# A change to a kernel

A Trainium2 kernel in Tile. Each change is traced through the code before it is run; then its result is given, and at the end why.

## The inputs

From the reference program:

~~~python
D_MODEL = 1024
BATCH = 1
SEQ = 512
DEPTH = 1
CHUNK = 64
EPS = 1e-6
POOL_WINDOWS = (2, 4, 8, 16)
POOL_WIDTH = D_MODEL
POOL_GROUP = POOL_WIDTH // len(POOL_WINDOWS)
LRU_WIDTH = D_MODEL
LRU_BLOCKS = 16
LRU_BLOCK = LRU_WIDTH // LRU_BLOCKS
CONV_WIDTH = 4
LRU_C = 8.0
SB_HEADS = 8
SB_HEAD_DIM = 128
SB_WIDTH = SB_HEADS * SB_HEAD_DIM
Q_BLOCK = 128
N_BRANCH = 3
IN_COLS = POOL_WIDTH + LRU_WIDTH + 3 * SB_WIDTH + N_BRANCH * D_MODEL
D_FF = ((8 * D_MODEL + 3 * 256 - 1) // (3 * 256)) * 256
kernel_name = "hybrid_pool_rglru_stickbreak_block"
_drawn_inputs = setup_inputs
def setup_inputs(seed: int = 0) -> dict:
    key = jax.random.key(seed)
    ks = jax.random.split(key, 24)
    f32 = jnp.float32
    nrm = lambda k, shape, s: jax.random.normal(k, shape, f32) * s
    u = jax.random.uniform(ks[13], (DEPTH, LRU_WIDTH), f32, minval=0.9, maxval=0.999)
    p = u ** (1.0 / LRU_C)
    lru_lambda = jnp.log(p) - jnp.log1p(-p)
    return {
        "x": nrm(ks[0], (BATCH, SEQ, D_MODEL), 1.0),
        "norm_mix": 1.0 + nrm(ks[1], (DEPTH, D_MODEL), 0.02),
        "w_in": nrm(ks[2], (DEPTH, D_MODEL, IN_COLS), D_MODEL ** -0.5),
        "b_gate": nrm(ks[3], (DEPTH, N_BRANCH * D_MODEL), 0.01),
        "w_pool": nrm(ks[4], (DEPTH, len(POOL_WINDOWS), POOL_GROUP, POOL_GROUP), POOL_GROUP ** -0.5),
        "pool_scale": 1.0 + nrm(ks[5], (DEPTH, POOL_WIDTH), 0.1),
        "conv_w": nrm(ks[6], (DEPTH, CONV_WIDTH, LRU_WIDTH), CONV_WIDTH ** -0.5),
        "conv_b": nrm(ks[7], (DEPTH, LRU_WIDTH), 0.01),
        "w_rg": nrm(ks[8], (DEPTH, LRU_BLOCKS, LRU_BLOCK, LRU_BLOCK), LRU_BLOCK ** -0.5),
        "b_rg": nrm(ks[9], (DEPTH, LRU_WIDTH), 0.01),
        "w_ig": nrm(ks[10], (DEPTH, LRU_BLOCKS, LRU_BLOCK, LRU_BLOCK), LRU_BLOCK ** -0.5),
        "b_ig": nrm(ks[11], (DEPTH, LRU_WIDTH), 0.01),
        "lru_lambda": lru_lambda,
        "q_norm": 1.0 + nrm(ks[14], (DEPTH, SB_HEAD_DIM), 0.02),
        "k_norm": 1.0 + nrm(ks[15], (DEPTH, SB_HEAD_DIM), 0.02),
        "w_branch": nrm(ks[16], (DEPTH, N_BRANCH, D_MODEL, D_MODEL), D_MODEL ** -0.5),
        "w_out": nrm(ks[17], (DEPTH, D_MODEL, D_MODEL), D_MODEL ** -0.5),
        "norm_ffn": 1.0 + nrm(ks[18], (DEPTH, D_MODEL), 0.02),
        "w_ffn_gate": nrm(ks[19], (DEPTH, D_MODEL, D_FF), D_MODEL ** -0.5),
        "w_ffn_up": nrm(ks[20], (DEPTH, D_MODEL, D_FF), D_MODEL ** -0.5),
        "w_ffn_down": nrm(ks[21], (DEPTH, D_FF, D_MODEL), D_FF ** -0.5),
    }
def setup_inputs(seed=0):
    import zlib
    import numpy as np
    out = dict(_drawn_inputs(seed))
    spreads = {}
    factors = {'norm_mix': 3.849,
     'b_gate': 8.0,
     'b_rg': 56.405,
     'b_ig': 48.043,
     'q_norm': 8.0,
     'k_norm': 8.0,
     'norm_ffn': 4.571,
     'conv_b': 6.204}
    for name, (base, spread) in spreads.items():
        noise = np.random.default_rng([zlib.crc32(name.encode()), seed]).standard_normal(out[name].shape)
        drawn = base * np.exp(spread * noise) if base else spread * noise
        out[name] = __import__('jax').numpy.asarray(drawn.astype(out[name].dtype))
    for name, factor in factors.items():
        out[name] = (out[name] * factor).astype(out[name].dtype)
    return out
~~~

## The kernel

This version passes the check below.

~~~python
from contextlib import ExitStack
import concourse.bass as bass
import concourse.tile as tile
from concourse import mybir
from concourse.masks import make_identity
from concourse._compat import with_exitstack
F32 = mybir.dt.float32
F32R = mybir.dt.float32r
BF16 = mybir.dt.bfloat16
AF = mybir.ActivationFunctionType
ALU = mybir.AluOpType
AX = mybir.AxisListType
PSUM = bass.MemoryType.PSUM
P = 128
S = 512
D = 1024
KT = D // P
NS = S // P
DFF = 2816
NF = DFF // P
EPS = 1e-6
HD = 128
QSCALE = float(HD) ** -0.5
NEG = -1.0e30
VEC_SIZES = [
    ("norm_mix", 8), ("b_gate", 24), ("pool_scale", 8), ("conv_w", 32), ("conv_b", 8),
    ("b_rg", 8), ("b_ig", 8), ("lru_lambda", 8), ("q_norm", 1), ("k_norm", 1), ("norm_ffn", 8),
]
VOFF = {}
_o = 0
for _n, _s in VEC_SIZES:
    VOFF[_n] = _o
    _o += _s
NV = _o
ZSEG = {3: (0, 512), 0: (512, 128), 2: (640, 384), 1: (1024, 256)}
ZW = 1280
WTSEG = {0: (0, 0, 4), 1: (512, 1, 3), 3: (896, 2, 2), 2: (1152, 2, 2)}
WTW = 1408
@with_exitstack
def layer_kernel(ctx: ExitStack, tc: tile.TileContext, x, xt, vecs, w_in, w_pool, w_rg, w_ig,
                 w_branch, w_out, w_fg, w_fu, w_fd, out):
    nc = tc.nc
    act = nc.scalar.activation
    dve = nc.vector
    cst = ctx.enter_context(tc.tile_pool(name="cst", bufs=1))
    wp = ctx.enter_context(tc.tile_pool(name="wp", bufs=3))
    mp = ctx.enter_context(tc.tile_pool(name="mp", bufs=8))
    specs = []
    def cols(ap, k0, nk, c0, nc_):
        return ap[k0 * P:(k0 + nk) * P, c0:c0 + nc_].rearrange("(k p) c -> p k c", p=P)
    def add_chunk256(key, ap, c0):
        specs.append((key + (0,), cols(ap, 0, 4, c0, 256), 4, 256))
        specs.append((key + (1,), cols(ap, 4, 4, c0, 256), 4, 256))
    def add_qkv(g):
        for t in range(3):
            add_chunk256(("qkv", g, t), w_in, 2048 + t * 1024 + g * 256)
    def add_gate(br, c):
        add_chunk256(("gate", br, c), w_in, 5120 + br * 1024 + c * 256)
    def add_branch(br, c):
        add_chunk256(("br", br, c), w_branch[br], c * 256)
    def add_pool(g):
        add_chunk256(("pool", g), w_in, g * 256)
    def add_lru(c):
        add_chunk256(("lru", c), w_in, 1024 + c * 256)
    add_pool(0)
    add_pool(1)
    add_gate(0, 0)
    add_pool(2)
    add_gate(0, 1)
    add_pool(3)
    add_gate(0, 2)
    add_lru(0)
    add_branch(0, 0)
    add_gate(0, 3)
    for c in range(1, 4):
        add_lru(c)
        add_branch(0, c)
    add_qkv(0)
    for c in range(2):
        add_gate(1, c)
        add_branch(1, c)
    add_qkv(1)
    for c in range(2, 4):
        add_gate(1, c)
        add_branch(1, c)
    add_qkv(2)
    add_gate(2, 0)
    add_qkv(3)
    for c in range(1, 4):
        add_gate(2, c)
    for c in range(4):
        add_branch(2, c)
    for c in range(NF // 2):
        add_chunk256(("fg", c), w_fg, c * 256)
        add_chunk256(("fu", c), w_fu, c * 256)
    for e in range(2):
        for k in range(NF // 2):
            specs.append((("fd", e, k), cols(w_fd, 2 * k, 2, e * 512, 512), 2, 512))
    ready = {}
    state = {"i": 0}
    def load_split(src, shape, name, hl_alloc, dma_only=False):
        raw = wp.tile(shape, F32, tag="raw", name="raw" + name)
        nc.sync.dma_start(raw, src)
        hi, lo = hl_alloc(name)
        def split():
            act(hi, raw, AF.Copy)
            dve.tensor_tensor(lo, raw, hi.bitcast(F32), ALU.subtract)
        if dma_only:
            return hi, lo, split
        split()
        return hi, lo
    def emit_next():
        i = state["i"]
        if i >= len(specs):
            return
        key, src, a, b = specs[i]
        state["i"] = i + 1
        ready[key] = load_split(src, [P, a, b], str(i), lambda n: (
            wp.tile([P, a, b], F32R, tag="whi", name="whi" + n),
            wp.tile([P, a, b], F32R, tag="wlo", name="wlo" + n)))
    def weights(*key):
        while key not in ready:
            emit_next()
        while len(ready) < 3 and state["i"] < len(specs):
            emit_next()
        return ready.pop(key)
    def mm3(ps, lh, ll, rh, rl, start, stop):
        nc.tensor.matmul(ps, lh, rh, start=start, stop=False)
        nc.tensor.matmul(ps, lh, rl, start=False, stop=False)
        nc.tensor.matmul(ps, ll, rh, start=False, stop=stop)
    vt = cst.tile([P, NV], F32, tag="vt", name="vt")
    nc.sync.dma_start(vt, vecs)
    def vcol(name, i=0):
        o = VOFF[name] + i
        return vt[:, o:o + 1]
    idn = cst.tile([P, P], F32, tag="idn", name="idn")
    make_identity(nc, idn)
    ones = cst.tile([P, P], F32, tag="ones", name="ones")
    nc.gpsimd.memset(ones, 1.0)
    def rsqrt(y, ms, n, sfx):
        t = cst.tile([P, n], F32, tag="rsq" + sfx, name="rsq" + sfx)
        act(t, ms, AF.Ln)
        act(t, t, AF.Exp, scale=-0.5)
        dve.tensor_tensor(y, t, t, ALU.mult)
        dve.tensor_tensor(y, y, ms, ALU.mult)
        dve.tensor_scalar(y, y, -0.5, 1.5, ALU.mult, ALU.add)
        dve.tensor_tensor(y, y, t, ALU.mult)
    merged = []
    sp = ctx.enter_context(tc.tile_pool(name="sp", bufs=52))
    pmm = ctx.enter_context(tc.tile_pool(name="pmm", bufs=3, space=PSUM))
    def slot(name, dt=F32):
        return sp.tile([P, S], dt, tag="s", name=name)
    def slot_r(name):
        return slot(name, F32R)
    def split_hl(src, nm):
        h = slot_r(nm + "h")
        l = slot_r(nm + "l")
        act(h, src, AF.Copy)
        dve.tensor_tensor(l, src, h.bitcast(F32), ALU.subtract)
        return h, l
    bg = []
    def tick(n=1):
        for _ in range(n):
            if bg:
                bg.pop(0)()
    def chan_chunk(key, rhs, nticks=0):
        pss = [pmm.tile([P, S], F32, tag="mm", name="ps_" + "_".join(map(str, key)) + f"_{j}")
               for j in range(2)]
        for half in range(2):
            wh, wl = weights(*key, half)
            for j in range(2):
                for kk in range(4):
                    k = 4 * half + kk
                    cs = slice(j * P, (j + 1) * P)
                    mm3(pss[j], wh[:, kk, cs], wl[:, kk, cs], rhs[k][0], rhs[k][1],
                        k == 0, k == KT - 1)
                tick(nticks)
        return pss
    def merge(br, c, pss, gts):
        for j in range(2):
            if br == 0:
                m = mp.tile([P, S], F32, tag="m", name=f"m{c}{j}")
                dve.tensor_tensor(m, pss[j], gts[j], ALU.mult)
                merged.append(m)
            else:
                m = merged[2 * c + j]
                dve.tensor_tensor(gts[j], pss[j], gts[j], ALU.mult)
                dve.tensor_tensor(m, m, gts[j], ALU.add)
    with ExitStack() as mix:
        ap1 = mix.enter_context(tc.tile_pool(name="ap1", bufs=1))
        pz = mix.enter_context(tc.tile_pool(name="pz", bufs=1, space=PSUM))
        paux = mix.enter_context(tc.tile_pool(name="paux", bufs=2, space=PSUM))
        xta = ap1.tile([P, 4, S], F32, tag="qk", name="xta", bufs=1)
        xtb = [ap1.tile([P, 2, S], F32, tag="A", name=f"xtb{i}", bufs=2) for i in range(2)]
        xts = [xta[:, k, :] for k in range(4)] + [xtb[k // 2][:, k % 2, :] for k in range(4)]
        def load_xt(k):
            nc.sync.dma_start(xts[k], xt[k * P:(k + 1) * P, :])
        ht = []
        def make_h(k):
            hh = slot_r(f"hh{k}")
            hl = slot_r(f"hl{k}")
            gcol = vcol("norm_mix", k)
            act(hh, xts[k], AF.Copy, scale=gcol)
            dve.scalar_tensor_tensor(hl, xts[k], gcol, hh.bitcast(F32), ALU.mult, ALU.subtract)
            ht.append((hh, hl))
        emit_next()
        for k in range(4):
            load_xt(k)
            make_h(k)
        emit_next()
        for k in range(4, KT):
            load_xt(k)
            make_h(k)
        emit_next()
        idb = cst.tile([P, P], BF16, tag="idb", name="idb")
        make_identity(nc, idb)
        mask = cst.tile([P, P], BF16, tag="mask", name="mask")
        nc.gpsimd.memset(mask, 0.0)
        nc.gpsimd.affine_select(out=mask, in_=mask, compare_op=ALU.is_gt, fill=NEG, base=0,
                                pattern=[[-1, P]], channel_multiplier=1)
        invpos = cst.tile([P, 16], F32, tag="invpos", name="invpos")
        for i in range(16):
            nc.gpsimd.memset(invpos[:, i:i + 1], 1.0 / (i + 1))
        wth = ap1.tile([P, WTW], F32R, tag="wth", name="wth")
        wtl = ap1.tile([P, WTW], F32R, tag="wtl", name="wtl")
        zpad = slice(WTSEG[3][0], WTSEG[3][0] + P)
        nc.gpsimd.memset(wth[:, zpad].bitcast(F32), 0.0)
        nc.gpsimd.memset(wtl[:, zpad].bitcast(F32), 0.0)
        rx16 = cst.tile([P, 16], F32, tag="rx16", name="rx16")
        rx2 = cst.tile([P, 16], F32, tag="rx2", name="rx2")
        rx = cst.tile([P, NS], F32, tag="rx", name="rx")
        rb = ap1.tile([P, S], F32, tag="rb", name="rb")
        def input_rms():
            ssq = cst.tile([P, NS], F32, tag="ssqa", name="ssqa")
            ms = cst.tile([P, NS], F32, tag="msa", name="msa")
            xa = ap1.tile([P, 2, D], F32, tag="qk", name="xa", bufs=1)
            xb = [ap1.tile([P, D], F32, tag="A", name=f"xb{i}", bufs=2) for i in range(2)]
            for s, t in enumerate([xa[:, 0, :], xa[:, 1, :], xb[0], xb[1]]):
                nc.sync.dma_start(t, x[s * P:(s + 1) * P, :])
                act(t, t, AF.Square, accum_out=ssq[:, s:s + 1])
            dve.tensor_scalar(ms, ssq, 1.0 / D, EPS, ALU.mult, ALU.add)
            rsqrt(rx, ms, NS, "a")
            ps = paux.tile([P, S], F32, tag="aux", name="rbps")
            for s in range(NS):
                dg = slot(f"dg{s}")
                dve.tensor_scalar(dg[:, 0:P], idn, rx[:, s:s + 1], None, ALU.mult)
                nc.tensor.matmul(ps[:, s * P:(s + 1) * P], ones, dg[:, 0:P], start=True, stop=True)
            dve.tensor_copy(rb, ps)
            for t in range(2):
                for j in range(2):
                    dve.tensor_copy(rx16.rearrange("p (t s j) -> p t s j", t=2, j=2)[:, t, :, j], rx)
            dve.tensor_tensor(rx2, rx16, rx16, ALU.mult)
            dve.tensor_scalar(rx2, rx2, 1.0 / HD, None, ALU.mult)
        qg = cst.tile([P, 1], F32, tag="qg", name="qg")
        dve.tensor_scalar(qg, vcol("q_norm"), QSCALE, None, ALU.mult)
        lam = vt[:, VOFF["lru_lambda"]:VOFF["lru_lambda"] + 8]
        lt = [cst.tile([P, 8], F32, tag=f"lt{i}", name=f"lt{i}") for i in range(5)]
        nlam, eb, ex, s2, acc = lt
        dve.tensor_scalar(nlam, lam, -1.0, None, ALU.mult)
        dve.tensor_tensor(ex, nlam, lam, ALU.min)
        nc.gpsimd.memset(eb, 2.718281828459045)
        nc.gpsimd.tensor_tensor(ex, eb, ex, ALU.pow)
        dve.tensor_scalar(s2, ex, 2.0, None, ALU.add)
        dve.reciprocal(s2, s2)
        dve.tensor_tensor(ex, ex, s2, ALU.mult)
        dve.tensor_tensor(s2, ex, ex, ALU.mult)
        dve.tensor_scalar(acc, s2, 1.0 / 17, 1.0 / 15, ALU.mult, ALU.add)
        for n in (13, 11, 9, 7, 5, 3, 1):
            dve.tensor_tensor(acc, acc, s2, ALU.mult)
            dve.tensor_scalar(acc, acc, 1.0 / n, None, ALU.add)
        dve.tensor_tensor(acc, acc, ex, ALU.mult)
        dve.tensor_scalar(nlam, nlam, 0.0, 0.5, ALU.max, ALU.mult)
        dve.tensor_tensor(acc, acc, nlam, ALU.add)
        cpos = cst.tile([P, 8], F32, tag="cpos", name="cpos")
        cneg = cst.tile([P, 8], F32, tag="cneg", name="cneg")
        dve.tensor_scalar(cpos, acc, 8.0, None, ALU.mult)
        dve.tensor_scalar(cneg, acc, -16.0, None, ALU.mult)
        def tok_chunk(key, nticks=0):
            pss = [pmm.tile([P, 2, 256], F32, tag="mm", name="ps_" + "_".join(map(str, key)) + f"_{j}")
                   for j in range(2)]
            for half in range(2):
                wh, wl = weights(*key, half)
                for h in range(2):
                    for s in (2 * h, 2 * h + 1):
                        ts_ = slice(s * P, (s + 1) * P)
                        for kk in range(4):
                            k = 4 * half + kk
                            mm3(pss[h][:, s % 2, :], ht[k][0][:, ts_], ht[k][1][:, ts_],
                                wh[:, kk, :], wl[:, kk, :], k == 0 and s % 2 == 0,
                                k == KT - 1 and s % 2 == 1)
                    tick(nticks)
            return pss
        ypool = []
        pool_p = {}
        pool_w = {}
        def load_pool_weights(h):
            raw = wp.tile([P, 4, 256], F32, tag="raw", name=f"rawp{h}")
            nc.sync.dma_start(raw, w_pool[2 * h:2 * h + 2].rearrange("g (k p) c -> p (g k) c", p=P))
            hi = ap1.tile([P, 4, 256], F32R, tag="lhr", name=f"wph{h}", bufs=1)
            lo = ap1.tile([P, 4, 256], F32R, tag="llr", name=f"wpl{h}", bufs=1)
            act(hi, raw, AF.Copy)
            dve.tensor_tensor(lo, raw, hi.bitcast(F32), ALU.subtract)
            pool_w[h] = (hi, lo)
        def evac_u(ps, name):
            u = slot(name)
            act(u, ps, AF.Copy)
            return u
        def pool_mean(g, j, u):
            w = 2 << g
            dve.tensor_tensor(u, u, rb, ALU.mult)
            prev, sh = u, 1
            while sh < w:
                nxt = slot(f"pw{g}{j}{sh}")
                dve.tensor_copy(nxt[:, 0:sh], prev[:, 0:sh])
                dve.tensor_tensor(nxt[:, sh:], prev[:, sh:], prev[:, 0:S - sh], ALU.add)
                prev = nxt
                sh *= 2
            dve.scalar_tensor_tensor(prev[:, 0:w - 1], prev[:, 0:w - 1], float(w),
                                     invpos[:, 0:w - 1], ALU.mult, ALU.mult)
            dve.scalar_tensor_tensor(u, prev, 1.0 / w, u, ALU.mult, ALU.subtract)
            ph = slot_r(f"ph{g}{j}")
            pl = slot_r(f"pl{g}{j}")
            act(ph, u, AF.Copy)
            dve.tensor_tensor(pl, u, ph.bitcast(F32), ALU.subtract)
            pool_p.setdefault(g, []).append((ph, pl))
        def pool_back(g, j):
            wh, wl = pool_w[g // 2]
            hl = pool_p[g]
            ps = paux.tile([P, S], F32, tag="aux", name=f"pps{g}{j}")
            for kk in range(2):
                k = 2 * (g % 2) + kk
                cs = slice(j * P, (j + 1) * P)
                mm3(ps, wh[:, k, cs], wl[:, k, cs], hl[kk][0], hl[kk][1], kk == 0, kk == 1)
            yh = slot_r(f"yph{g}{j}")
            yl = slot_r(f"ypl{g}{j}")
            sc = vcol("pool_scale", 2 * g + j)
            act(yh, ps, AF.Copy, scale=sc)
            dve.scalar_tensor_tensor(yl, ps, sc, yh.bitcast(F32), ALU.mult, ALU.subtract)
            ypool.append((yh, yl))
        def pool_chunk(g):
            pss = chan_chunk(("pool", g), ht, 1)
            us = [evac_u(pss[j], f"up{g}{j}") for j in range(2)]
            for j in range(2):
                bg.append(lambda j=j, u=us[j]: pool_mean(g, j, u))
            for j in range(2):
                bg.append(lambda j=j: pool_back(g, j))
        def gate_evac(br, c, pss):
            gts = []
            for j in range(2):
                gt = slot(f"gt{br}{c}{j}")
                dve.tensor_tensor(gt, pss[j], rb, ALU.mult)
                act(gt, gt, AF.Sigmoid, bias=vcol("b_gate", 8 * br + 2 * c + j))
                gts.append(gt)
            return gts
        lw = []
        def load_lru_weights():
            for nm, src in (("r", w_rg), ("i", w_ig)):
                raw = wp.tile([P, 8, P], F32, tag="raw", name="rawl" + nm)
                nc.gpsimd.memset(raw, 0.0)
                bd = src.rearrange("(t two) i j -> two i t j", two=2)
                for two in range(2):
                    q = slice(64 * two, 64 * two + 64)
                    nc.sync.dma_start(raw[q, :, q], bd[two])
                hi = ap1.tile([P, 8, P], F32R, tag="lh" + nm, name="lh" + nm)
                lo = ap1.tile([P, 8, P], F32R, tag="ll" + nm, name="ll" + nm)
                act(hi, raw, AF.Copy)
                dve.tensor_tensor(lo, raw, hi.bitcast(F32), ALU.subtract)
                lw.append((hi, lo))
        lru = {}
        def lru_conv(ct, u):
            dve.tensor_tensor(u, u, rb, ALU.mult)
            xc = slot(f"xc{ct}")
            dve.tensor_scalar(xc, u, vcol("conv_w", 24 + ct), vcol("conv_b", ct), ALU.mult, ALU.add)
            for d in range(1, 4):
                dve.scalar_tensor_tensor(xc[:, d:], u[:, 0:S - d], vcol("conv_w", 8 * (3 - d) + ct),
                                         xc[:, d:], ALU.mult, ALU.add)
            xh = slot_r(f"xch{ct}")
            xl = slot_r(f"xcl{ct}")
            act(xh, xc, AF.Copy)
            dve.tensor_tensor(xl, xc, xh.bitcast(F32), ALU.subtract)
            lru[ct] = [xc, xh, xl]
        def lru_gates(ct):
            xc, xh, xl = lru[ct]
            res = []
            for (hi, lo), bn, nm in ((lw[0], "b_rg", "r"), (lw[1], "b_ig", "i")):
                ps = paux.tile([P, S], F32, tag="aux", name=f"lg{nm}{ct}")
                mm3(ps, hi[:, ct, :], lo[:, ct, :], xh, xl, True, True)
                t = slot(f"lt{nm}{ct}")
                act(t, ps, AF.Sigmoid, bias=vcol(bn, ct))
                res.append(t)
            r, ig = res
            dve.tensor_tensor(ig, ig, xc, ALU.mult)
            lru[ct] = [r, ig]
        def lru_tanh(cts):
            for ct in cts:
                t = slot(f"th{ct}")
                act(t, lru[ct][0], AF.Tanh, scale=cpos[:, ct:ct + 1])
                lru[ct].append(t)
        def lru_exp(cts):
            for ct in cts:
                r = lru[ct][0]
                act(r, r, AF.Exp, scale=cneg[:, ct:ct + 1])
        def lru_sqrt(cts):
            for ct in cts:
                s_ = slot(f"sq{ct}")
                act(s_, lru[ct][2], AF.Sqrt)
                lru[ct].append(s_)
        ylru = {}
        def lru_scan(ct):
            e, ix, t, s_ = lru.pop(ct)
            dve.scalar_tensor_tensor(t, e, 1.0, t, ALU.add, ALU.mult)
            dve.tensor_scalar(t, t, -1.0, 1.0, ALU.mult, ALU.add)
            dve.scalar_tensor_tensor(s_, t, 1.0, s_, ALU.add, ALU.mult)
            dve.tensor_tensor(s_, s_, ix, ALU.mult)
            h = slot(f"h{ct}")
            dve.tensor_tensor_scan(h, t, s_, 0.0, ALU.mult, ALU.add)
            ylru[ct] = h
        def lru_chunk(c):
            pss = chan_chunk(("lru", c), ht, 1)
            for j in range(2):
                u = evac_u(pss[j], f"lu{c}{j}")
                bg.append(lambda ct=2 * c + j, u=u: lru_conv(ct, u))
            for j in range(2):
                bg.append(lambda ct=2 * c + j: lru_gates(ct))
            cts = (2 * c, 2 * c + 1)
            for f in (lru_tanh, lru_exp, lru_sqrt):
                bg.append(lambda f=f: f(cts))
            for ct in cts:
                bg.append(lambda ct=ct: lru_scan(ct))
        g0 = {}
        def gate0(c):
            g0[c] = gate_evac(0, c, chan_chunk(("gate", 0, c), ht, 1))
        def branch0(c):
            merge(0, c, chan_chunk(("br", 0, c), ypool, 1), g0.pop(c))
        pool_chunk(0)
        load_pool_weights(0)
        input_rms()
        pool_chunk(1)
        gate0(0)
        bg.append(lambda: load_pool_weights(1))
        pool_chunk(2)
        gate0(1)
        pool_chunk(3)
        bg.append(load_lru_weights)
        gate0(2)
        lru_chunk(0)
        branch0(0)
        gate0(3)
        for c in range(1, 4):
            lru_chunk(c)
            branch0(c)
        ysb = {}
        ysb_hl = {}
        def qkv_group(g, nticks):
            qk = ap1.tile([P, 2, NS, 256], F32, tag="qk", name=f"qk{g}", bufs=1)
            ssq = ap1.tile([P, 16], F32, tag="assq", name=f"assq{g}", bufs=2)
            rs = ap1.tile([P, 16], F32, tag="ars", name=f"ars{g}", bufs=2)
            for t in range(2):
                pss = tok_chunk(("qkv", g, t), nticks)
                for h in range(2):
                    act(qk[:, t, 2 * h:2 * h + 2, :], pss[h], AF.Copy)
                    sq = slot(f"sq{g}{t}{h}")
                    act(sq, pss[h].rearrange("p a b -> p (a b)"), AF.Square)
                    dve.tensor_reduce(ssq[:, 8 * t + 4 * h:8 * t + 4 * h + 4],
                                      sq.rearrange("p (a b) -> p a b", b=HD), AX.X, ALU.add)
            dve.tensor_tensor(ssq, ssq, rx2, ALU.mult)
            dve.tensor_scalar(ssq, ssq, EPS, None, ALU.add)
            rsqrt(rs, ssq, 16, f"q{g}")
            dve.tensor_tensor(rs, rs, rx16, ALU.mult)
            pss = tok_chunk(("qkv", g, 2), nticks)
            v = []
            for h in range(2):
                vh = slot_r(f"v{g}{h}h")
                vl = slot_r(f"v{g}{h}l")
                for i in range(2):
                    rc = rx[:, 2 * h + i:2 * h + i + 1]
                    c = slice(256 * i, 256 * i + 256)
                    act(vh[:, c], pss[h][:, i, :], AF.Copy, scale=rc)
                    dve.scalar_tensor_tensor(vl[:, c], pss[h][:, i, :], rc, vh[:, c].bitcast(F32),
                                             ALU.mult, ALU.subtract)
                v.append((vh, vl))
            return qk, v, rs
        def head_tasks(g, j, qk, v, rs):
            h = 2 * g + j
            st = {}
            def scale():
                for t in range(2):
                    blk = qk[:, t, :, j * HD:(j + 1) * HD]
                    r = rs.rearrange("p (t s j) -> p t s j", t=2, j=2)[:, t, :, j:j + 1]
                    dve.tensor_tensor(blk, blk, r.to_broadcast([P, NS, HD]), ALU.mult)
            def trans():
                for t, gcol in ((0, qg), (1, vcol("k_norm"))):
                    pt = paux.tile([P, S], F32, tag="aux", name=f"pq{h}{t}")
                    for s in range(NS):
                        nc.tensor.transpose(pt[:, s * P:(s + 1) * P],
                                            qk[:, t, s, j * HD:(j + 1) * HD], idn)
                    a = slot_r(f"qkh{h}{t}")
                    b = slot_r(f"qkl{h}{t}")
                    act(a, pt, AF.Copy, scale=gcol)
                    dve.scalar_tensor_tensor(b, pt, gcol, a.bitcast(F32), ALU.mult, ALU.subtract)
                    st[t] = (a, b)
            def scores():
                z = pz.tile([P, 1536], F32, tag="z", name=f"z{h}")
                qh, ql = st[0]
                kh, kl = st[1]
                for i in (3, 0, 2, 1):
                    c0, n = ZSEG[i]
                    ii = slice(i * P, (i + 1) * P)
                    w = max(n, 256)
                    mm3(z[:, c0:c0 + w], qh[:, ii], ql[:, ii], kh[:, 0:w], kl[:, 0:w], True, False)
                    nc.tensor.matmul(z[:, c0 + n - P:c0 + n], idb, mask, start=False, stop=True)
                A = ap1.tile([P, ZW], F32, tag="A", name=f"A{h}", bufs=2)
                zz = z[:, 0:ZW]
                act(A, zz, AF.Abs)
                act(A, A, AF.Exp, scale=-1.0)
                act(A, A, AF.Ln, bias=1.0)
                dve.scalar_tensor_tensor(A, zz, 0.0, A, ALU.max, ALU.add)
                for c0, n in ZSEG.values():
                    seg = A[:, c0:c0 + n][:, ::-1]
                    dve.tensor_tensor_scan(seg, ones[:, 0:1].to_broadcast([P, n]), seg, 0.0,
                                           ALU.mult, ALU.add)
                dve.tensor_tensor(A, zz, A, ALU.subtract)
                st["A"] = A
            def expw():
                A = st["A"]
                act(A, A, AF.Exp)
            def wtrans():
                A = st["A"]
                for c0, blocks in ((0, [(i, 0) for i in range(4)]),
                                   (512, [(i, 1) for i in range(1, 4)]),
                                   (1024, [(3, 3), (2, 2), (3, 2)])):
                    pt = paux.tile([P, S], F32, tag="aux", name=f"pw{h}_{c0}")
                    for n, (i, k) in enumerate(blocks):
                        zc = ZSEG[i][0] + k * P
                        nc.tensor.transpose(pt[:, n * P:(n + 1) * P], A[:, zc:zc + P], idn)
                    n = len(blocks) * P
                    act(wth[:, c0:c0 + n], pt[:, 0:n], AF.Copy)
                    dve.tensor_tensor(wtl[:, c0:c0 + n], pt[:, 0:n], wth[:, c0:c0 + n].bitcast(F32),
                                      ALU.subtract)
            def yout():
                ps = paux.tile([P, S], F32, tag="aux", name=f"py{h}")
                for n, k in enumerate((0, 1, 2, 3)):
                    c0, q0, nq = WTSEG[k]
                    vh, vl = v[k // 2]
                    vs = slice((k % 2) * 256 + j * HD, (k % 2) * 256 + (j + 1) * HD)
                    ws = slice(c0, c0 + nq * P)
                    mm3(ps[:, q0 * P:], vh[:, vs], vl[:, vs], wth[:, ws], wtl[:, ws], n == 0, n == 3)
                if g < 2:
                    y = slot(f"ysb{h}")
                    dve.tensor_copy(y, ps)
                    ysb[h] = y
                else:
                    ysb_hl[h] = split_hl(ps, f"ys{h}")
            return scale, trans, scores, expw, wtrans, yout
        def queue_attention(g, *qkv):
            a, b = head_tasks(g, 0, *qkv), head_tasks(g, 1, *qkv)
            nop = lambda: None
            bg.extend([a[0], a[1], b[0], a[2], b[1], nop, nop, a[3], nop, a[4], b[2], a[5],
                       nop, nop, b[3], nop, b[4], nop, b[5]])
        def gate_branch(br, cs):
            for c in cs:
                gts = gate_evac(br, c, chan_chunk(("gate", br, c), ht, 1))
                merge(br, c, chan_chunk(("br", br, c), ylru_hl, 1), gts)
        queue_attention(0, *qkv_group(0, 1))
        ylru_hl = [split_hl(ylru.pop(ct), f"yl{ct}") for ct in range(KT)]
        gate_branch(1, (0, 1))
        queue_attention(1, *qkv_group(1, 1))
        gate_branch(1, (2, 3))
        queue_attention(2, *qkv_group(2, 1))
        def gate2(c, n=1):
            return gate_evac(2, c, chan_chunk(("gate", 2, c), ht, n))
        g2 = [gate2(0)]
        queue_attention(3, *qkv_group(3, 1))
        for h in range(4):
            bg.append(lambda h=h: ysb_hl.update({h: split_hl(ysb.pop(h), f"ys{h}")}))
        g2 += [gate2(1), gate2(2, 2), gate2(3, 3)]
        tick(len(bg))
    mt = []
    wo = {}
    def load_out(e):
        for kp in range(4):
            raw = wp.tile([P, 2, 512], F32, tag="raw", name=f"rawo{e}{kp}")
            nc.sync.dma_start(raw, cols(w_out, 2 * kp, 2, e * 512, 512))
            for i in range(2):
                wo[e, 2 * kp + i] = split_hl(raw[:, i, :], f"wo{e}{kp}{i}")
    for c in range(4):
        merge(2, c, chan_chunk(("br", 2, c), ysb_hl), g2[c])
        for j in range(2):
            mt.append(split_hl(merged[2 * c + j], f"mt{c}{j}"))
        if c == 1:
            load_out(0)
    load_out(1)
    with ExitStack() as ffn:
        hp = ffn.enter_context(tc.tile_pool(name="hp", bufs=16))
        tp = ffn.enter_context(tc.tile_pool(name="tp", bufs=6))
        pp = ffn.enter_context(tc.tile_pool(name="pp", bufs=5, space=PSUM))
        def scratch(name):
            return tp.tile([P, S], F32, tag="t", name=name)
        def h2_tile(name):
            return hp.tile([P, S], F32R, tag="h", name=name)
        x1 = [[None, None] for _ in range(NS)]
        ssq2 = cst.tile([P, NS, 2], F32, tag="ssqb", name="ssqb")
        ms2 = cst.tile([P, NS], F32, tag="msb", name="msb")
        rs2 = cst.tile([P, NS], F32, tag="rsb", name="rsb")
        h2 = [(h2_tile(f"h2h{k}"), h2_tile(f"h2l{k}")) for k in range(KT)]
        x1n = {}
        def out_proj(s):
            ts_ = slice(s * P, (s + 1) * P)
            for e in range(2):
                xr = scratch(f"xr{s}{e}")
                nc.sync.dma_start(xr, x[ts_, e * 512:(e + 1) * 512])
                ps = pmm.tile([P, S], F32, tag="mm", name=f"po{s}{e}")
                for k in range(KT):
                    wh, wl = wo[e, k]
                    mm3(ps, mt[k][0][:, ts_], mt[k][1][:, ts_], wh, wl, k == 0, k == KT - 1)
                t = mp.tile([P, S], F32, tag="m", name=f"x1{s}{e}")
                dve.tensor_tensor(t, ps, xr, ALU.add)
                x1[s][e] = t
                xn = scratch(f"xn{s}{e}")
                act(xn, t, AF.Square, accum_out=ssq2[:, s, e:e + 1])
                x1n[s, e] = xn
            c = slice(s, s + 1)
            dve.tensor_tensor(ms2[:, c], ssq2[:, s, 0:1], ssq2[:, s, 1:2], ALU.add)
            dve.tensor_scalar(ms2[:, c], ms2[:, c], 1.0 / D, EPS, ALU.mult, ALU.add)
            rsqrt(rs2[:, c], ms2[:, c], 1, f"b{s}")
            for e in range(2):
                dve.tensor_scalar(x1n[s, e], x1[s][e], rs2[:, c], None, ALU.mult)
        def h2_half(hf):
            hs = slice(256 * hf, 256 * hf + 256)
            for kp in range(KT // 2):
                pt = pp.tile([P, 2, 256], F32, tag="mm", name=f"pt2_{hf}{kp}")
                for i in range(2):
                    k = 2 * kp + i
                    for s in (2 * hf, 2 * hf + 1):
                        nc.tensor.transpose(pt[:, i, (s % 2) * P:(s % 2 + 1) * P],
                                            x1n[s, k // 4][:, (k % 4) * P:(k % 4 + 1) * P], idn)
                for i in range(2):
                    k = 2 * kp + i
                    gcol = vcol("norm_ffn", k)
                    hh, hl = h2[k]
                    act(hh[:, hs], pt[:, i, :], AF.Copy, scale=gcol)
                    dve.scalar_tensor_tensor(hl[:, hs], pt[:, i, :], gcol, hh[:, hs].bitcast(F32),
                                             ALU.mult, ALU.subtract)
        for s in range(NS):
            out_proj(s)
            if s == 2:
                h2_half(0)
        def tok_proj(key, e, nk, lhs, finish):
            pss = [(pmm if e == 1 and s < 3 else pp).tile([P, S], F32, tag="mm", name=f"po_{key}{e}{s}")
                   for s in range(NS)]
            for kc in range(nk // 2):
                wh, wl = weights(key, e, kc)
                for s in range(NS):
                    ts_ = slice(s * P, (s + 1) * P)
                    for kk in range(2):
                        k = 2 * kc + kk
                        mm3(pss[s], lhs[k][0][:, ts_], lhs[k][1][:, ts_], wh[:, kk, :], wl[:, kk, :],
                            k == 0, k == nk - 1)
            for s in range(NS):
                finish(e, s, pss[s])
        acts = []
        for c in range(NF // 2):
            pss = {}
            for nm in ("fg", "fu"):
                pss[nm] = [(pmm if nm == "fg" else pp).tile([P, S], F32, tag="mm", name=f"p{nm}{c}{j}")
                           for j in range(2)]
                split = c == 0 and nm == "fg"
                ww = {}
                for hf in range(2 if split else 1):
                    hs = slice(256 * hf, 256 * hf + 256) if split else slice(0, S)
                    for half in range(2):
                        if hf == 0:
                            ww[half] = weights(nm, c, half)
                        wh, wl = ww[half]
                        for j in range(2):
                            cs = slice(j * P, (j + 1) * P)
                            for kk in range(4):
                                k = 4 * half + kk
                                mm3(pss[nm][j][:, hs], wh[:, kk, cs], wl[:, kk, cs],
                                    h2[k][0][:, hs], h2[k][1][:, hs], k == 0, k == KT - 1)
                    if split and hf == 0:
                        h2_half(1)
            for j in range(2):
                sg = scratch(f"sg{c}{j}")
                act(sg, pss["fg"][j], AF.Silu)
                dve.tensor_tensor(sg, sg, pss["fu"][j], ALU.mult)
                h = slot_r(f"ah{c}{j}")
                l = slot_r(f"al{c}{j}")
                act(h, sg, AF.Copy)
                dve.tensor_tensor(l, sg, h.bitcast(F32), ALU.subtract)
                acts.append((h, l))
        def finish_out(e, s, ps):
            o = scratch(f"o{e}{s}")
            dve.tensor_tensor(o, ps, x1[s][e], ALU.add)
            nc.sync.dma_start(out[s * P:(s + 1) * P, e * 512:(e + 1) * 512], o)
        for e in range(2):
            tok_proj("fd", e, NF, acts, finish_out)
_INS = ["x", "xt", "vecs", "w_in", "w_pool", "w_rg", "w_ig", "w_branch", "w_out",
        "w_ffn_gate", "w_ffn_up", "w_ffn_down"]
def kernel(**inputs):
    import numpy as _np
    import concourse.bacc as _bacc
    import concourse.tile as _tile
    from concourse import mybir as _mybir
    from concourse.bass_utils import run_bass_kernel_spmd as _run
    nc = _bacc.Bacc("TRN2", target_bir_lowering=False, num_devices=1)
    lay = {n: inputs[n][0] for n in _INS if n not in ("xt", "vecs")}
    lay["xt"] = inputs["x"][0].T
    lay["vecs"] = _np.concatenate([inputs[n].reshape(-1, P) for n, _ in VEC_SIZES]).T
    arrays, args = {}, []
    for name in _INS:
        a = _np.ascontiguousarray(lay[name])
        arrays[f"in_{name}_dram"] = a
        args.append(nc.dram_tensor(f"in_{name}_dram", a.shape, _mybir.dt.from_np(a.dtype),
                                   kind="ExternalInput").ap())
    o = nc.dram_tensor("out_0_dram", (1, S, D), F32, kind="ExternalOutput").ap()
    with _tile.TileContext(nc) as tc:
        layer_kernel(tc, *args, o[0])
    r = _run(nc, [arrays], core_ids=[0])
    return r.results[0]["out_0_dram"]
~~~

## The check

Each version is built for the chip and then run in the instruction-level simulator with its race detector on. The run must end, and the outputs must be finite and agree with the reference within bounds. A version can fail by a data race, a semaphore race, a deadlock, NaN or inf, wrong values, a read of memory that it has not written, or a refusal by the build. The simulator fills memory that was never written with NaN and refuses most reads of bytes that still belong to an earlier tile. Tile gives a tile its slot at its first write; tiles of one tag take their slots in the order in which the code first writes them, while other ready work may be reordered; a deadlock over slots is found when the kernel is built. The race detector takes semaphore waits and drains, with what follows from them, as order. Queue order serves between TensorE's matmuls and transposes, except in the row-tile case below; on another engine it does not order a compute instruction's write after an earlier compute instruction's read, whatever the distance. It also counts as data races, when nothing orders them, two engines on one PSUM bank and 32-partition quadrant, reads included; two matmuls from different row tiles of one tiling mode into one bank and quadrant; and two Pool instructions in which different Q7 cores both read or both write the same 16 partitions, the cores being counted from each operand's start partition. A wait on an engine's compute instruction covers its earlier compute instructions. Most reads of SBUF or PSUM bytes last written under another tensor's name are refused, padding included.

## Change 1, to the kernel above

~~~diff
--- before.py
+++ after.py
@@ -32,10 +32,10 @@
     VOFF[_n] = _o
     _o += _s
 NV = _o
-ZSEG = {3: (0, 512), 0: (512, 128), 2: (640, 384), 1: (1024, 256)}
-ZW = 1280
-WTSEG = {0: (0, 0, 4), 1: (512, 1, 3), 3: (896, 2, 2), 2: (1152, 2, 2)}
-WTW = 1408
+ZSEG = {3: (0, 0, 512), 0: (1, 0, 128), 2: (1, 128, 384), 1: (1, 512, 256)}
+ZW = (512, 768)
+WTSEG = {0: (0, 0, 0), 1: (1, 0, 1), 3: (2, 0, 2), 2: (2, 256, 2)}
+WTW = (512, 384, 512)
 @with_exitstack
 def layer_kernel(ctx: ExitStack, tc: tile.TileContext, x, xt, vecs, w_in, w_pool, w_rg, w_ig,
                  w_branch, w_out, w_fg, w_fu, w_fd, out):
@@ -115,6 +115,16 @@
             return
         key, src, a, b = specs[i]
         state["i"] = i + 1
+        if i == 0:
+            hi = wp.tile([P, a, b], F32R, tag="whi", name="whi0")
+            lo = wp.tile([P, a, b], F32R, tag="wlo", name="wlo0")
+            raw = wp.tile([P, a, b], F32, tag="raw", name="raw0")
+            state["first"] = lambda c: (
+                nc.sync.dma_start(raw[:, c, :], src[:, c, :]),
+                act(hi[:, c, :], raw[:, c, :], AF.Copy),
+                dve.tensor_tensor(lo[:, c, :], raw[:, c, :], hi[:, c, :].bitcast(F32), ALU.subtract))
+            ready[key] = hi, lo
+            return
         ready[key] = load_split(src, [P, a, b], str(i), lambda n: (
             wp.tile([P, a, b], F32R, tag="whi", name="whi" + n),
             wp.tile([P, a, b], F32R, tag="wlo", name="wlo" + n)))
@@ -137,8 +147,13 @@
     make_identity(nc, idn)
     ones = cst.tile([P, P], F32, tag="ones", name="ones")
     nc.gpsimd.memset(ones, 1.0)
+    def use_log_exp():
+        if state.get("act") != "log_exp":
+            tc.keep_in_program_order(nc.scalar.preload_act_table_set("natural_log_exp_and_others"))
+            state["act"] = "log_exp"
     def rsqrt(y, ms, n, sfx):
         t = cst.tile([P, n], F32, tag="rsq" + sfx, name="rsq" + sfx)
+        use_log_exp()
         act(t, ms, AF.Ln)
         act(t, t, AF.Exp, scale=-0.5)
         dve.tensor_tensor(y, t, t, ALU.mult)
@@ -190,9 +205,12 @@
         ap1 = mix.enter_context(tc.tile_pool(name="ap1", bufs=1))
         pz = mix.enter_context(tc.tile_pool(name="pz", bufs=1, space=PSUM))
         paux = mix.enter_context(tc.tile_pool(name="paux", bufs=2, space=PSUM))
-        xta = ap1.tile([P, 4, S], F32, tag="qk", name="xta", bufs=1)
-        xtb = [ap1.tile([P, 2, S], F32, tag="A", name=f"xtb{i}", bufs=2) for i in range(2)]
-        xts = [xta[:, k, :] for k in range(4)] + [xtb[k // 2][:, k % 2, :] for k in range(4)]
+        def staging(nm):
+            a = ap1.tile([P, 4, S], F32, tag="qk", name=nm, bufs=1)
+            return [a[:, k, :] for k in range(4)] + [
+                ap1.tile([P, S], F32, tag=t, name=f"{nm}{t}{i}", bufs=2)
+                for t in ("A0", "A1") for i in range(2)]
+        xts = staging("xt")
         def load_xt(k):
             nc.sync.dma_start(xts[k], xt[k * P:(k + 1) * P, :])
         ht = []
@@ -205,6 +223,8 @@
             ht.append((hh, hl))
         emit_next()
         for k in range(4):
+            if k % 2 == 0:
+                state["first"](slice(k, k + 2))
             load_xt(k)
             make_h(k)
         emit_next()
@@ -221,25 +241,26 @@
         invpos = cst.tile([P, 16], F32, tag="invpos", name="invpos")
         for i in range(16):
             nc.gpsimd.memset(invpos[:, i:i + 1], 1.0 / (i + 1))
-        wth = ap1.tile([P, WTW], F32R, tag="wth", name="wth")
-        wtl = ap1.tile([P, WTW], F32R, tag="wtl", name="wtl")
-        zpad = slice(WTSEG[3][0], WTSEG[3][0] + P)
-        nc.gpsimd.memset(wth[:, zpad].bitcast(F32), 0.0)
-        nc.gpsimd.memset(wtl[:, zpad].bitcast(F32), 0.0)
+        wth = [ap1.tile([P, w], F32R, tag=f"wth{i}", name=f"wth{i}") for i, w in enumerate(WTW)]
+        wtl = [ap1.tile([P, w], F32R, tag=f"wtl{i}", name=f"wtl{i}") for i, w in enumerate(WTW)]
+        nc.gpsimd.memset(wth[2][:, 0:P].bitcast(F32), 0.0)
+        nc.gpsimd.memset(wtl[2][:, 0:P].bitcast(F32), 0.0)
         rx16 = cst.tile([P, 16], F32, tag="rx16", name="rx16")
         rx2 = cst.tile([P, 16], F32, tag="rx2", name="rx2")
         rx = cst.tile([P, NS], F32, tag="rx", name="rx")
         rb = ap1.tile([P, S], F32, tag="rb", name="rb")
         def input_rms():
-            ssq = cst.tile([P, NS], F32, tag="ssqa", name="ssqa")
+            ssq = cst.tile([P, NS, 2], F32, tag="ssqa", name="ssqa")
             ms = cst.tile([P, NS], F32, tag="msa", name="msa")
-            xa = ap1.tile([P, 2, D], F32, tag="qk", name="xa", bufs=1)
-            xb = [ap1.tile([P, D], F32, tag="A", name=f"xb{i}", bufs=2) for i in range(2)]
-            for s, t in enumerate([xa[:, 0, :], xa[:, 1, :], xb[0], xb[1]]):
-                nc.sync.dma_start(t, x[s * P:(s + 1) * P, :])
-                act(t, t, AF.Square, accum_out=ssq[:, s:s + 1])
-            dve.tensor_scalar(ms, ssq, 1.0 / D, EPS, ALU.mult, ALU.add)
+            for n, t in enumerate(staging("xs")):
+                sj, ej = divmod(n, 2)
+                nc.sync.dma_start(t, x[sj * P:(sj + 1) * P, ej * 512:(ej + 1) * 512])
+                act(t, t, AF.Square, accum_out=ssq[:, sj, ej:ej + 1])
+            dve.tensor_tensor(ms, ssq[:, :, 0], ssq[:, :, 1], ALU.add)
+            dve.tensor_scalar(ms, ms, 1.0 / D, EPS, ALU.mult, ALU.add)
             rsqrt(rx, ms, NS, "a")
+            bg[0:0] = [lambda: None, rms_broadcast]
+        def rms_broadcast():
             ps = paux.tile([P, S], F32, tag="aux", name="rbps")
             for s in range(NS):
                 dg = slot(f"dg{s}")
@@ -349,6 +370,7 @@
             for j in range(2):
                 gt = slot(f"gt{br}{c}{j}")
                 dve.tensor_tensor(gt, pss[j], rb, ALU.mult)
+                state["act"] = "sigmoid"
                 act(gt, gt, AF.Sigmoid, bias=vcol("b_gate", 8 * br + 2 * c + j))
                 gts.append(gt)
             return gts
@@ -392,6 +414,7 @@
             dve.tensor_tensor(ig, ig, xc, ALU.mult)
             lru[ct] = [r, ig]
         def lru_tanh(cts):
+            state["act"] = "lru"
             for ct in cts:
                 t = slot(f"th{ct}")
                 act(t, lru[ct][0], AF.Tanh, scale=cpos[:, ct:ct + 1])
@@ -451,7 +474,8 @@
             branch0(c)
         ysb = {}
         ysb_hl = {}
-        def qkv_group(g, nticks):
+        def qkv_group(g):
+            nticks = 1
             qk = ap1.tile([P, 2, NS, 256], F32, tag="qk", name=f"qk{g}", bufs=1)
             ssq = ap1.tile([P, 16], F32, tag="assq", name=f"assq{g}", bufs=2)
             rs = ap1.tile([P, 16], F32, tag="ars", name=f"ars{g}", bufs=2)
@@ -467,19 +491,20 @@
             dve.tensor_scalar(ssq, ssq, EPS, None, ALU.add)
             rsqrt(rs, ssq, 16, f"q{g}")
             dve.tensor_tensor(rs, rs, rx16, ALU.mult)
+            v = []
+            queue_attention(g, qk, v, rs)
             pss = tok_chunk(("qkv", g, 2), nticks)
-            v = []
             for h in range(2):
                 vh = slot_r(f"v{g}{h}h")
                 vl = slot_r(f"v{g}{h}l")
                 for i in range(2):
-                    rc = rx[:, 2 * h + i:2 * h + i + 1]
+                    act(vh[:, 256 * i:256 * i + 256], pss[h][:, i, :], AF.Copy,
+                        scale=rx[:, 2 * h + i:2 * h + i + 1])
+                for i in range(2):
                     c = slice(256 * i, 256 * i + 256)
-                    act(vh[:, c], pss[h][:, i, :], AF.Copy, scale=rc)
-                    dve.scalar_tensor_tensor(vl[:, c], pss[h][:, i, :], rc, vh[:, c].bitcast(F32),
-                                             ALU.mult, ALU.subtract)
+                    dve.scalar_tensor_tensor(vl[:, c], pss[h][:, i, :], rx[:, 2 * h + i:2 * h + i + 1],
+                                             vh[:, c].bitcast(F32), ALU.mult, ALU.subtract)
                 v.append((vh, vl))
-            return qk, v, rs
         def head_tasks(g, j, qk, v, rs):
             h = 2 * g + j
             st = {}
@@ -499,81 +524,85 @@
                     act(a, pt, AF.Copy, scale=gcol)
                     dve.scalar_tensor_tensor(b, pt, gcol, a.bitcast(F32), ALU.mult, ALU.subtract)
                     st[t] = (a, b)
-            def scores():
-                z = pz.tile([P, 1536], F32, tag="z", name=f"z{h}")
+            def scores(a):
+                z = pz.tile([P, 512 * (a + 1)], F32, tag=f"z{a}", name=f"z{h}_{a}")
                 qh, ql = st[0]
                 kh, kl = st[1]
-                for i in (3, 0, 2, 1):
-                    c0, n = ZSEG[i]
+                for i in ((3,), (0, 2, 1))[a]:
+                    _, c0, n = ZSEG[i]
                     ii = slice(i * P, (i + 1) * P)
                     w = max(n, 256)
                     mm3(z[:, c0:c0 + w], qh[:, ii], ql[:, ii], kh[:, 0:w], kl[:, 0:w], True, False)
                     nc.tensor.matmul(z[:, c0 + n - P:c0 + n], idb, mask, start=False, stop=True)
-                A = ap1.tile([P, ZW], F32, tag="A", name=f"A{h}", bufs=2)
-                zz = z[:, 0:ZW]
+                A = ap1.tile([P, ZW[a]], F32, tag=f"A{a}", name=f"A{h}_{a}", bufs=2)
+                zz = z[:, 0:ZW[a]]
                 act(A, zz, AF.Abs)
+                use_log_exp()
                 act(A, A, AF.Exp, scale=-1.0)
                 act(A, A, AF.Ln, bias=1.0)
                 dve.scalar_tensor_tensor(A, zz, 0.0, A, ALU.max, ALU.add)
-                for c0, n in ZSEG.values():
-                    seg = A[:, c0:c0 + n][:, ::-1]
-                    dve.tensor_tensor_scan(seg, ones[:, 0:1].to_broadcast([P, n]), seg, 0.0,
-                                           ALU.mult, ALU.add)
+                for t, c0, n in ZSEG.values():
+                    if t == a:
+                        seg = A[:, c0:c0 + n][:, ::-1]
+                        dve.tensor_tensor_scan(seg, ones[:, 0:1].to_broadcast([P, n]), seg, 0.0,
+                                               ALU.mult, ALU.add)
                 dve.tensor_tensor(A, zz, A, ALU.subtract)
-                st["A"] = A
+                st["A", a] = A
             def expw():
-                A = st["A"]
-                act(A, A, AF.Exp)
+                for a in range(2):
+                    A = st["A", a]
+                    act(A, A, AF.Exp)
             def wtrans():
-                A = st["A"]
-                for c0, blocks in ((0, [(i, 0) for i in range(4)]),
-                                   (512, [(i, 1) for i in range(1, 4)]),
-                                   (1024, [(3, 3), (2, 2), (3, 2)])):
-                    pt = paux.tile([P, S], F32, tag="aux", name=f"pw{h}_{c0}")
-                    for n, (i, k) in enumerate(blocks):
-                        zc = ZSEG[i][0] + k * P
-                        nc.tensor.transpose(pt[:, n * P:(n + 1) * P], A[:, zc:zc + P], idn)
-                    n = len(blocks) * P
-                    act(wth[:, c0:c0 + n], pt[:, 0:n], AF.Copy)
-                    dve.tensor_tensor(wtl[:, c0:c0 + n], pt[:, 0:n], wth[:, c0:c0 + n].bitcast(F32),
-                                      ALU.subtract)
+                for n, (c0, blocks) in enumerate(((0, [(i, 0) for i in range(4)]),
+                                                  (0, [(i, 1) for i in range(1, 4)]),
+                                                  (P, [(3, 3), (2, 2), (3, 2)]))):
+                    pt = paux.tile([P, S], F32, tag="aux", name=f"pw{h}_{n}")
+                    for m, (i, k) in enumerate(blocks):
+                        a, zc, _ = ZSEG[i]
+                        zc += k * P
+                        nc.tensor.transpose(pt[:, m * P:(m + 1) * P], st["A", a][:, zc:zc + P], idn)
+                    w = len(blocks) * P
+                    act(wth[n][:, c0:c0 + w], pt[:, 0:w], AF.Copy)
+                    dve.tensor_tensor(wtl[n][:, c0:c0 + w], pt[:, 0:w],
+                                      wth[n][:, c0:c0 + w].bitcast(F32), ALU.subtract)
             def yout():
                 ps = paux.tile([P, S], F32, tag="aux", name=f"py{h}")
                 for n, k in enumerate((0, 1, 2, 3)):
-                    c0, q0, nq = WTSEG[k]
+                    t, c0, q0 = WTSEG[k]
                     vh, vl = v[k // 2]
                     vs = slice((k % 2) * 256 + j * HD, (k % 2) * 256 + (j + 1) * HD)
-                    ws = slice(c0, c0 + nq * P)
-                    mm3(ps[:, q0 * P:], vh[:, vs], vl[:, vs], wth[:, ws], wtl[:, ws], n == 0, n == 3)
+                    ws = slice(c0, c0 + (4 - q0) * P)
+                    mm3(ps[:, q0 * P:], vh[:, vs], vl[:, vs], wth[t][:, ws], wtl[t][:, ws],
+                        n == 0, n == 3)
                 if g < 2:
                     y = slot(f"ysb{h}")
                     dve.tensor_copy(y, ps)
                     ysb[h] = y
                 else:
                     ysb_hl[h] = split_hl(ps, f"ys{h}")
-            return scale, trans, scores, expw, wtrans, yout
+            return scale, trans, lambda: scores(0), lambda: scores(1), expw, wtrans, yout
         def queue_attention(g, *qkv):
             a, b = head_tasks(g, 0, *qkv), head_tasks(g, 1, *qkv)
             nop = lambda: None
-            bg.extend([a[0], a[1], b[0], a[2], b[1], nop, nop, a[3], nop, a[4], b[2], a[5],
-                       nop, nop, b[3], nop, b[4], nop, b[5]])
+            bg.extend([a[0], a[1], b[0], a[2], a[3], b[1], nop, a[4], b[2], a[5], b[3], a[6],
+                       nop, b[4], nop, b[5], nop, b[6]])
         def gate_branch(br, cs):
             for c in cs:
                 gts = gate_evac(br, c, chan_chunk(("gate", br, c), ht, 1))
                 merge(br, c, chan_chunk(("br", br, c), ylru_hl, 1), gts)
-        queue_attention(0, *qkv_group(0, 1))
+        qkv_group(0)
         ylru_hl = [split_hl(ylru.pop(ct), f"yl{ct}") for ct in range(KT)]
         gate_branch(1, (0, 1))
-        queue_attention(1, *qkv_group(1, 1))
+        qkv_group(1)
         gate_branch(1, (2, 3))
-        queue_attention(2, *qkv_group(2, 1))
+        qkv_group(2)
         def gate2(c, n=1):
             return gate_evac(2, c, chan_chunk(("gate", 2, c), ht, n))
         g2 = [gate2(0)]
-        queue_attention(3, *qkv_group(3, 1))
+        qkv_group(3)
         for h in range(4):
             bg.append(lambda h=h: ysb_hl.update({h: split_hl(ysb.pop(h), f"ys{h}")}))
-        g2 += [gate2(1), gate2(2, 2), gate2(3, 3)]
+        g2 += [gate2(1), gate2(2), gate2(3, 2)]
         tick(len(bg))
     mt = []
     wo = {}
~~~

### Trace

1. Hunks in order.
- `ZSEG`, `ZW`, `WTSEG`, `WTW`: score and weight segments gain a tile index.
- `emit_next`, `i == 0`: the first weight chunk is loaded and split by a stored closure `state["first"]`.
- `use_log_exp`: an activation-table preload, called by `rsqrt` and `scores`.
- `staging`: `qk` plus four `[P,S]` tiles with tags `A0` and `A1`, used for both `xt` and `xs`.
- `wth`, `wtl`: three tiles each.
- `input_rms`: eight half-row loads, `ssq` `[P,4,2]`, with the broadcast moved into `bg`.
- `state["act"]` markings in `gate_evac` and `lru_tanh`.
- `qkv_group`: attention is queued before `v` exists, and the `v` loops are regrouped.
- `scores(a)`: PSUM tags `z0`, `z1`; SBUF tags `A0`, `A1`. `expw`, `wtrans`, `yout` and the queue order follow.
- The tail calls: `gate2(2)`, `gate2(3, 2)`.

2. Score segments. `z0` is `[P,512]`, one bank; `z1` is `[P,1024]`, two banks. PSUM: `pmm` 3 + `pz` 3 + `paux` 2 = 8 banks, exactly full. In `z1`, i=0 writes 0:256 and its mask adds at 0:128. Then i=2 writes 128:512 with `start=True`. Does that damage segment 0? The Trainium skill's PSUM page says `first_mm` clears bits over the bank and not data, and segment 0's group has already had its last matmul. Columns 0:128 keep their sums. The mask for i=2 lands at 384:512; i=1 fills 512:768 in the second bank, mask at 640:768. For `z0`, 0:512 with the mask at 384:512. `ZW` (512, 768) covers exactly the written columns, so no unwritten column is read.

3. Transposed weights. The third entry starts at `P` with (3,3) at 128, (2,2) at 256, (3,2) at 384. `WTSEG[3]` = (2, 0, 2) reads 0:256: the zero pad for query 2, then (3,3). `WTSEG[2]` reads 256:512: (2,2), (3,2). Widths `(4 - q0) * P` are 512, 384, 256, 256, matching `ps[:, q0 * P:]`. The pad is written by `memset(wth[2][:, 0:P]...)` and its `wtl` twin, and no later write touches 0:128. Sources: i=3 comes from `A0` at k*128; i=2 from `A1` at 128+k*128, last 384; i=1 from 512+k*128, last 640. All correct.

4. First chunk. Can `hi` be read before both halves exist? `first` runs at k=0 with slice(0,2) and at k=2 with slice(2,4), before the second `emit_next()` and long before `weights("pool", 0, 0)`. The loop covers all four k rows. Raw, hi and lo are first written ahead of chunk 1's tiles, so the tag order holds: three chunks against three buffers.

5. Staging. n=0..7 gives `divmod(n, 2)`: (0,0), (0,1) ... (3,1), each `[P,512]`, the right half rows. `xs` first writes follow the `make_h` reads of `xt` in code order, so qk, `A0` and `A1` can be released. All eight `ssq` columns are written before the add of the two strided `[P,4]` views; then 1/D and EPS.

6. `rms_broadcast` is deferred: is `rb` read too early? After `pool_chunk(0)`, `bg` is [m,m,b,b]; the insertion makes [nop, rms, m, m, b, b]. `tick` stands inside the j loop, so `pool_chunk(1)` makes four pops: nop, rms, m00, m01. The first reader of `rb` is `pool_mean`, one pop after its writer; `gate0(0)` evacuates later. `rx16` and `rx2` are also written there, before `qkv_group(0)`.

7. The shift by two entries and the single-buffered pool weights. `gate0(0)` pops b00, b01, m10, m11, leaving b10, b11. Then load_pool_weights(1) is appended third. All four readers of `pool_w[0]` (b00, b01, b10, b11) are emitted before the overwrite of tag `lhr`. `pool_chunk(2)` pops those three and empties the queue. `pool_chunk(3)` leaves 4, `load_lru_weights` makes 5, and `gate0(2)` pops all pool work. `ypool` has 8 entries before `branch0(0)`, and `lhr` is free for the LRU weights, loaded in `lru_chunk(0)` before its gates.

8. `v` is queued empty. Entering `qkv_group(0)`, `bg` holds 7 LRU tasks (two gates, tanh, exp, sqrt, two scans). Eight ticks over t=0,1 drain them, so `ylru` is complete. Then 18 attention tasks are queued; the t=2 chunk pops a0, a1, b0, a2. None indexes `v`. The first `yout` is a6, the twelfth entry, reached after both `v.append` calls, on the same list object. `gate_branch` gives 16 ticks against 14 left, so the queue is empty before group 1; the same for group 2.

9. Groups 2 and 3. After group 2, 14 remain; `gate2(0)` pops a3, b1, nop, a4. Group 3 overwrites tag `qk` with `bufs=1`: is group 2's `qk` still needed? Its readers are scale and trans, the last being b1, already popped. t=0 pops b2, a5, b3, a6; t=1 pops nop, b4, nop, b5. The t=2 chunk pops nop, b6, then a0, a1 of group 3, after `rs` is computed. No slot cycle appears. The tail holds 16+4 = 20 tasks; the gates pop 4, 4, 8 and `tick(len(bg))` the last 4 splits.

10. `A0`/`A1` with two buffers: at most heads a and b overlap; the next group's first A comes after b5. `sp` slots: groups 0 and 1 hold ht 16, ylru_hl 16, v 4, q/k 4, ysb up to 4, gates 2, about 46 of 52. b1 now follows a3, so two heads' q/k do not overlap. The tail holds ht 16, g2 8, ysb 4, ysb_hl 8, v 4, q/k 4 = 44 at most.

11. SBUF in bytes: sp 106496, mp 16384, wp 36864. ap1: 8192 + 10240 + 11264 + 2048 + 16384 + 256 = 48384. cst about 3072 with 32-byte padding. Sum 211200 against about 208 KiB. The A and wth totals are unchanged; `ssqa` grows from 16 to 32 bytes. It fits.

12. Table preload. Could a stale `state["act"]` give wrong functions? It only decides whether a preload is emitted. The skill's ScalarE page says a compiler pass puts a load before each activation that needs one, and that this set holds exp and ln. Keeping the preload in program order adds edges along code order, and steps 6 to 10 found code order feasible. The bodies of `preload_act_table_set` and `keep_in_program_order` are not printed, so they are not judged.

13. `v` regrouping: `vh` halves are written by ScalarE, then each `vl` half reads its own `vh` half and PSUM; operands are as before, one PSUM tensor input each.

14. Weighing: no fault was met. The riskiest new access is `v[k // 2]` in `yout` on a list filled after queuing, closed by `bg.extend([a[0], a[1], b[0], a[2], ...` with only four ticks before the appends. The residual risk is the unseen preload call. A pass is expected.

Verdict before the run: it passes the check (chance of passing: 86 in 100).

### Result

The version passed the check.

## Why change 1 passed

A near version read memory that it had not written, or went out of bounds:

~~~text
RuntimeError: Attempt to read data for sbuf tensor rb_192 (id: 51) accessed memory that's uninitialized
~~~

From that version to this one:

~~~diff
--- before.py
+++ after.py
@@ -260,5 +260,5 @@
             dve.tensor_scalar(ms, ms, 1.0 / D, EPS, ALU.mult, ALU.add)
             rsqrt(rx, ms, NS, "a")
-            bg.extend([lambda: None, rms_broadcast])
+            bg[0:0] = [lambda: None, rms_broadcast]
         def rms_broadcast():
             ps = paux.tile([P, S], F32, tag="aux", name="rbps")
~~~

The delicate place is `rb`. The old `input_rms` wrote it inline. This change moves the write into the queued task `rms_broadcast`, while `pool_mean` reads `rb` from the same queue.

After `pool_chunk(0)`, `bg` holds two `pool_mean` and two `pool_back` tasks. `bg[0:0] = [lambda: None, rms_broadcast]` puts the writer in front. The four ticks of `pool_chunk(1)` then pop the no-op, `rms_broadcast` and both `pool_mean` tasks. The write `dve.tensor_copy(rb, ps)` therefore precedes `dve.tensor_tensor(u, u, rb, ALU.mult)` in code order, and Tile orders the pair.

The near version differs only in `bg.extend([lambda: None, rms_broadcast])`. Its queue is mean, mean, back, back, no-op, broadcast, so the same four ticks pop both means and both backs first. The first `pool_mean` reads `rb` with no earlier write. The message names `rb_192` as uninitialized, which matches. The rule comes from the check: a version can fail by a read of memory that it has not written. Tile, for its part, derives dependencies from the order in which the code emits accesses.

The trace in hindsight. The forecast was right. Step 6 decided it: it lists the queue as nop, rms, m, m, b, b, and places the first reader of `rb` one pop after the writer. The near run confirms that this order matters. Step 14 named the late-filled `v` as the riskiest access. That order also holds: `a[6]` is twelfth of 18 tasks, and four ticks precede the appends. Recounted: 8 PSUM banks, 211200 bytes, 20 tail tasks with 16 popped by the gates.



Step 12 rested on unprinted bodies of `preload_act_table_set` and `keep_in_program_order`, and "adds edges along code order" was a guess. The pass settles that they build and run in the simulator. Their effect on a chip is not run.

To carry over. When a write is moved from inline code into a task queue, pop the queue by hand tick by tick and check that the writer comes out before every queued or direct reader of that tile.
